# A change to a kernel

A Trainium2 kernel in raw Bass. Each change is traced through the code before it is run; then its result is given, and at the end why.

## The inputs

From the reference program:

~~~python
D_MODEL = 1024
BATCH = 1
SEQ = 256
DEPTH = 2
CHUNK = 64
EPS = 1e-6
NEG_LARGE = -1e30
N_MOD = 6
GLA_HEADS = 4
GLA_DK = 64
GLA_DV = 128
GLA_GATE_RANK = 16
GLA_GATE_NORMALIZER = 16.0
SWA_Q_HEADS = 8
SWA_KV_HEADS = 2
SWA_HEAD_DIM = 64
SWA_WINDOW_CHUNKS = 2
HGRN_HEADS = 4
HGRN_DK = 128
HGRN_DV = 128
N_BRANCHES = 3
BRANCH_WIDTH = 512
D_FF = 2816
N_EXPERTS = 8
TOP_K = 2
D_FF_EXPERT = 3584
MOE_BLOCK = 128
IN_SPLITS = (
    GLA_HEADS * GLA_DK, GLA_HEADS * GLA_DK, GLA_HEADS * GLA_DV, GLA_HEADS * GLA_DV, GLA_GATE_RANK,
    SWA_Q_HEADS * SWA_HEAD_DIM, SWA_KV_HEADS * SWA_HEAD_DIM, SWA_KV_HEADS * SWA_HEAD_DIM,
    HGRN_HEADS * HGRN_DK, HGRN_HEADS * HGRN_DK, HGRN_HEADS * HGRN_DV, HGRN_HEADS * HGRN_DV,
)
D_IN = sum(IN_SPLITS)
kernel_name = 'hybrid_gla_swa_hgrn2_moe_adaln'
_drawn_inputs = setup_inputs
def setup_inputs(seed: int = 0) -> dict:
    key = jax.random.key(seed)
    ks = jax.random.split(key, 24)
    f32 = jnp.float32
    n_dense = (DEPTH + 1) // 2
    n_moe = DEPTH // 2
    def nrm(k, shape, fan_in):
        return jax.random.normal(k, shape, f32) * (fan_in ** -0.5)
    def rnd(k, shape, scale):
        return jax.random.normal(k, shape, f32) * scale
    return {
        'x': jax.random.normal(ks[0], (BATCH, SEQ, D_MODEL), f32),
        'c': jax.random.normal(ks[1], (BATCH, D_MODEL), f32),
        'w_mod': nrm(ks[2], (DEPTH, D_MODEL, N_MOD * D_MODEL), D_MODEL) * 0.5,
        'b_mod': rnd(ks[3], (DEPTH, N_MOD * D_MODEL), 0.02),
        'norm_g': 1.0 + rnd(ks[4], (DEPTH, 4, D_MODEL), 0.05),
        'w_in': nrm(ks[5], (DEPTH, D_MODEL, D_IN), D_MODEL),
        'gla_w_gate': nrm(ks[6], (DEPTH, GLA_GATE_RANK, GLA_HEADS * GLA_DK), GLA_GATE_RANK),
        'gla_b_gate': rnd(ks[7], (DEPTH, GLA_HEADS * GLA_DK), 0.1),
        'gla_norm_g': 1.0 + rnd(ks[8], (DEPTH, GLA_DV), 0.05),
        'swa_sinks': rnd(ks[9], (DEPTH, SWA_Q_HEADS), 1.0),
        'hgrn_lb': rnd(ks[10], (DEPTH, HGRN_HEADS * HGRN_DK), 1.0),
        'hgrn_norm_g': 1.0 + rnd(ks[11], (DEPTH, HGRN_DV), 0.05),
        'w_branch': nrm(ks[12], (DEPTH, N_BRANCHES, BRANCH_WIDTH, D_MODEL), BRANCH_WIDTH),
        'w_merge': nrm(ks[13], (DEPTH, D_MODEL, N_BRANCHES * D_MODEL), D_MODEL),
        'b_merge': rnd(ks[14], (DEPTH, N_BRANCHES * D_MODEL), 0.1),
        'w_out': nrm(ks[15], (DEPTH, D_MODEL, D_MODEL), D_MODEL),
        'ffn_w_gate': nrm(ks[16], (n_dense, D_MODEL, D_FF), D_MODEL),
        'ffn_w_up': nrm(ks[17], (n_dense, D_MODEL, D_FF), D_MODEL),
        'ffn_w_down': nrm(ks[18], (n_dense, D_FF, D_MODEL), D_FF),
        'moe_router': nrm(ks[19], (n_moe, D_MODEL, N_EXPERTS), D_MODEL),
        'moe_w_gate': nrm(ks[20], (n_moe, N_EXPERTS, D_MODEL, D_FF_EXPERT), D_MODEL),
        'moe_w_up': nrm(ks[21], (n_moe, N_EXPERTS, D_MODEL, D_FF_EXPERT), D_MODEL),
        'moe_w_down': nrm(ks[22], (n_moe, N_EXPERTS, D_FF_EXPERT, D_MODEL), D_FF_EXPERT),
    }
def setup_inputs(seed=0):
    import zlib
    import numpy as np
    out = dict(_drawn_inputs(seed))
    spreads = {}
    factors = {}
    for name, (base, spread) in spreads.items():
        noise = np.random.default_rng([zlib.crc32(name.encode()), seed]).standard_normal(out[name].shape)
        drawn = base * np.exp(spread * noise) if base else spread * noise
        out[name] = jnp.asarray(drawn.astype(out[name].dtype))
    for name, factor in factors.items():
        out[name] = (out[name] * factor).astype(out[name].dtype)
    return out
~~~

## The kernel

This version passes the check below. Parts that the changes do not touch are left out, as marked.

~~~python
from contextlib import ExitStack
import concourse.bass as bass
from concourse import mybir
F32 = mybir.dt.float32
F32R = mybir.dt.float32r
BF16 = mybir.dt.bfloat16
I32 = mybir.dt.int32
ALU = mybir.AluOpType
ACT = mybir.ActivationFunctionType
AX = mybir.AxisListType
P = 128
D = 1024
KD = D // P
SEQ = 256
NT = SEQ // P
# ... lines 16 to 20 left out
N_EXP = 8
ITEMS = 12
MAX_OVER = 3
FF = 256
N = 512
# ... lines 26 to 35 left out
U_MOE = U_MIX1 + MIX_UNITS
R_BMOD, R_NORM, R_MERGE, N_ROWS = 0, 24, 40, 52
T_ID, T_ARG = 0, 128
T_F32 = 128 + 9 * 128
# ... lines 40 to 45 stand in the diff
class Chain:
    def __init__(self, eng, sem, base=0):
        self.eng, self.sem, self.n, self.base = eng, sem, 0, base
    def link(self, ins):
        self.n += 1
        ins.then_inc(self.sem, 1)
        self.eng.wait_ge(self.sem, self.base + self.n)
# ... lines 53 to 57 left out
def program(nc, a, out):
    with ExitStack() as ctx:
        def sb(name, shape, dt=F32):
            return ctx.enter_context(nc.sbuf_tensor(name, shape, dt))
        def sem(name):
            return ctx.enter_context(nc.semaphore(name))
# ... lines 64 to 66 left out
        x_hi = sb("x_hi", [P, KD * SEQ], F32R)
        x_lo = sb("x_lo", [P, KD * SEQ], F32R)
        a_hi = sb("a_hi", [P, 2 * SEQ], F32R)
        a_lo = sb("a_lo", [P, 2 * SEQ], F32R)
        r_hi = sb("r_hi", [P, KD * N_EXP], F32R)
        r_lo = sb("r_lo", [P, KD * N_EXP], F32R)
# ... lines 73 to 79 left out
        glr_t = sb("glr_t", [17, SEQ])
        head_gain = sb("head_gain", [P, 2 * P])
        sinks = sb("sinks", [P, DEPTH * 8])
        c_rows = sb("c_rows", [KD, P])
        c_col = sb("c_col", [P, KD])
        mod_col = sb("mod_col", [P, DEPTH * 12, 4])
        s_col = sb("s_col", [P, KD])
        b_col = sb("b_col", [P, KD])
# ... lines 88 to 95 left out
        mem = sb("mem", [P, mem_words])
        ids = sb("ids", [1, 4], I32)
        m_bf = sb("m_bf", [P, NT * N_EXP], BF16)
# ... lines 99 to 111 left out
        work = carve(4096)
# ... lines 113 to 117 left out
        xhat = gates[:, 0:2048]
        e_buf, q_buf, k_buf, p_buf = [work[:, 1024 * i:1024 * i + 1024] for i in range(4)]
        mod_ring = work[:, 0:2048].rearrange("p (s n) -> p s n", n=N)
        mod_acc = work[:, 2048:3072].rearrange("p (s n) -> p s n", n=N)
        lb_row, om_row = work[:, 3072:3584], work[:, 3584:4096]
        h_tmp = mem[:, at[0] - 512 - 4096 - 1024 - 4096 - 1536:][:, 0:1024].rearrange("p (b n) -> p b n", n=512)
        silu_buf, act_buf = v_g[:, 0:512], v_g[:, 512:1024]
        y_acc, y_sb, hg_tmp = ft[:, 0:2048], ft[:, 2048:3072], ft[:, 3072:4096]
        sel, sel_w, sel_t = gate_g[:, 0:256], gate_g[:, 256:512], gate_g[:, 512:768]
        cur = gate_g[:, 768:776]
# ... lines 128 to 133 stand in the diff
        def banks(i, k=1):
            return ps[:, i:i + k, :].rearrange("p b n -> p (b n)")
        s_const = sem("constants_landed")
# ... lines 137 to 153 left out
        s_dch = sem("vector_chain")
        s_cols = sem("modulation_columns")
        s_ach = sem("scalar_chain")
        s_sq = sem("squares_summed")
# ... lines 158 to 160 left out
        s_xupd = sem("x_updated")
# ... lines 162 to 190 left out
        s_qe = sem("q_decayed")
        s_ke = sem("k_decayed")
# ... lines 193 to 201 left out
        s_fact = sem("ff_act")
        s_ftr = sem("ff_act_turned")
        s_fhi = sem("ff_act_hi")
# ... lines 205 to 210 stand in the diff
        s_tope = sem("top_exponent")
        s_rsp = sem("router_split")
        s_ids = sem("item_tables_ready")
        s_selw = sem("sel_w_ready")
        s_sel = sem("sel_ready")
# ... lines 216 to 225 left out
        s_mdch = sem("moe_vector_chain")
# ... lines 227 to 243 left out
        def load_up(sp, u, gate, up, e, j, k0):
            dst = ring[:, u.slot, :].rearrange("p (k n) -> p k n", n=N)
            for half, w in ((0, gate), (1, up)):
                src = w.rearrange("e (k p) f -> e p k f", p=P)[bass.ds(e, 1), :, k0:k0 + 4, bass.ds(j * FF, FF)]
# ... lines 248 to 281 left out
        def product(pe, u, left, acc, width, first, last, k0=0, groups=NT):
# ... lines 283 to 285 left out
            for k in range(4):
                for t in range(groups):
                    hi, lo = left(k0 + k, t)
                    for i, (l, r) in enumerate(((hi, wh), (hi, wl), (lo, wh))):
                        mm = nc.tensor.matmul(acc[t], l, r[:, k, 0:width], start=first and k == 0 and i == 0,
                                              stop=last and k == 3 and i == 2, skip_group_check=True)
            mm.then_inc(s_used, 1)
        def model_left(k, t):
            at = k * SEQ + t * P
            return x_hi[:, at:at + P], x_lo[:, at:at + P]
# ... lines 296 to 306 left out
        ARGS = [("G", p, t) for p in range(2) for t in range(NT)] + [("H", h, t) for h in range(4) for t in range(NT)]
# ... lines 308 to 319 left out
        def q_block(kind, i, t):
            return ft_block((6 if kind == "G" else 10) + i, t)
        def k_block(kind, i, t):
            return ft_block((8 if kind == "G" else 14) + i, t)
# ... lines 324 to 333 left out
        def _(sp):
# ... lines 335 to 391 left out
            with sp.If(over > 0):
                with sp.Fori(0, over) as r:
                    e = sp.value_load(ids[0:1, bass.ds(r + 1, 1)], min_val=0, max_val=N_EXP - 1)
                    ff_units(U_MOE, (r + N_EXP) * MOE_STEPS, wg, wu, wd, e, MOE_STEPS)
            sp.wait_ge(s_xupd, 2 * 2 * NT)
            sp.dma_start(out.rearrange("b (t p) d -> (b p) t d", p=P), x.rearrange("p (t d) -> p t d", d=D)) \
# ... lines 398 to 401 left out
        def _(pool):
            def mod_load(q, l, col, first=False):
                for k in range(KD):
# ... lines 405 to 407 left out
                    pool.dma_start(mod_ring[:, s, :], a["w_mod"][l, k * P:k * P + P, bass.ds(col, N)]) \
                        .then_inc(s_mod[s], 16)
            nc.gpsimd.memset(ones[:], 1.0).then_inc(s_const, 1)
            for l in range(DEPTH):
                if l == 1:
                    pool.wait_ge(s_heads, 2)
                for i, name in enumerate(("gla_norm_g", "hgrn_norm_g")):
                    pool.dma_start(head_gain[:, i * P:i * P + P], a[name][l:l + 1, :].to_broadcast([P, P])) \
                        .then_inc(s_gain, 16)
                if l == 1:
                    pool.wait_ge(s_sd, 6 + 1)
                    pool.dma_start(o_b, a["hgrn_lb"].rearrange("l n -> (l n)").unsqueeze(0).to_broadcast([P, 1024])) \
# ... lines 420 to 424 left out
                for i, (kind, n, t) in enumerate(ARGS):
# ... lines 426 to 430 left out
                        pool.wait_ge(s_sc, l * NR + rounds_before(i))
                    ev = e_buf.rearrange("p (v n) -> p v n", n=P)
                    kv = k_buf.rearrange("p (v n) -> p v n", n=P)
# ... lines 434 to 441 stand in the diff
                src = a["x"] if l == 0 else out
                pool.dma_start(x.rearrange("p (t d) -> p t d", d=D), src.rearrange("b (t p) d -> (b p) t d", p=P)) \
                    .then_inc(s_xre, 16)
                if l == 0:
# ... lines 446 to 448 left out
                    pool.wait_ge(s_xupd, 2 * NT)
                    pool.dma_start(out.rearrange("b (t p) d -> (b p) t d", p=P), x.rearrange("p (t d) -> p t d", d=D)) \
                        .then_inc(s_park, 16)
                if l == 1:
                    pool.wait_ge(s_evd, 24)
                    pool.dma_start(r_raw.rearrange("p (k e) -> p k e", e=N_EXP),
                                   a["moe_router"].rearrange("o (k p) e -> (o p) k e", p=P)).then_inc(s_router, 16)
        @block.scalar
        def _(act):
            ch = Chain(act, s_ach)
# ... lines 459 to 465 left out
            def square(src, t, dst=None):
                if squares[0]:
                    act.wait_ge(s_sq, squares[0])
                nc.scalar.activation(o_b if dst is None else dst, src, ACT.Square, accum_out=ssq[:, t:t + 1]) \
                    .then_inc(s_sq, 1)
# ... lines 471 to 476 stand in the diff
                    act.wait_ge(s_tmp, 4 * n + i + 1)
                    group_hi(h_tmp[:, i % 2, :], x_hi[:, i * 512:i * 512 + 512])
            def copy(dst, src, scale=1.0, fn=ACT.Copy):
                return nc.scalar.activation(dst, src, fn, scale=scale)
            def ff(base, d0, f0, steps, nt, first=None, early=(), behind=None):
# ... lines 482 to 500 left out
                for j, extra in enumerate(early or (None,)):
# ... lines 502 to 513 left out
            nc.scalar.activation(c_col[:], banks(4)[:, 0:KD], ACT.Silu).then_inc(s_cs, 1)
            for l in range(DEPTH):
                base = l * U_MIX1
                end = base + MIX_UNITS
                g_layer = 2 + l * G_LAYER
# ... lines 519 to 526 stand in the diff
                    act.wait_ge(s_lbd, 1)
                    nc.scalar.activation(o_b, o_b, ACT.Exp).then_inc(s_lbe, 1)
                    act.wait_ge(s_park, 16)
                def evac_win(c):
# ... lines 531 to 533 left out
                    for t in range(NT):
                        src = ps[:, pair(c) + t, :]
                        w = slice(t * N, t * N + N)
                        if c == 0:
                            ins = copy(stage_f[:, w], src)
                        elif c == 1:
                            ins = copy(stage_q[:, w], src, fn=ACT.Silu)
                        elif c == 2:
                            copy(stage_g[:, t * N:t * N + 256], src[:, 0:256], scale=0.125)
                            ins = copy(stage_g[:, t * N + 256:t * N + 512], src[:, 256:512])
                        elif c == 3:
                            ins = copy(misc[:, t * 272:t * 272 + 272], src[:, 0:272])
                        elif c == 4:
                            if t == 0:
                                act.wait_ge(s_logf, l + 1)
                            ins = copy(stage_f[:, w], src, scale=0.125)
                        elif c == 5:
                            ins = copy(v_g[:, w], src)
                        elif c == 6:
                            ins = copy(v_h[:, w], src)
                        elif c == 7:
                            ins = copy(gate_g[:, w], src, fn=ACT.Silu)
                        else:
                            ins = copy(gate_h[:, w], src, fn=ACT.Silu)
                        ins.then_inc(s_eva, 1)
# ... lines 559 to 595 left out
                def merge_done(k):
# ... lines 597 to 604 left out
                    if m == 5:
                        act.wait_ge(s_qe, NA * l + NA)
                        act.wait_ge(s_ke, NA * l + NA)
# ... lines 608 to 610 left out
                for i in range(4):
# ... lines 612 to 615 left out
                    nc.scalar.activation(k_buf[:, 0:nb * P], banks(6, 2)[:, 0:nb * P], ACT.Copy).then_inc(s_pt, 1)
# ... lines 617 to 620 left out
                def decay(i):
                    act.wait_ge(s_arg, NA * l + i + 1)
                    if i > 0:
                        act.wait_ge(s_qe, NA * l + i)
                        act.wait_ge(s_ke, NA * l + i)
                    nc.scalar.activation(e_buf, banks(4, 2), ACT.Exp).then_inc(s_exp, 1)
                def out_taken(r):
                    i, j = ROUNDS[r]
                    kind, n, t = ARGS[i]
                    act.wait_ge(s_o, NR * l + r + 1)
                    head = 2 * n + j if kind == "G" else n
                    dst = (o_a if kind == "G" else o_c)[:, t * N + head * P:t * N + head * P + P]
                    nc.scalar.activation(dst, banks(3)[:, (r % 2) * P:(r % 2) * P + P], ACT.Copy).then_inc(s_oe, 1)
                decay(0)
                for i in range(NA):
                    for r in [r for r, (q, _) in enumerate(ROUNDS) if q == i]:
# ... lines 637 to 648 left out
                def branch_hi(bi):
                    g = g_layer + 15 + 2 * bi
                    for i in range(2):
                        act.wait_ge(s_tr, g + i + 1)
                        at = (bi % 2) * 1024 + i * 512
                        group_hi(group_bank(g + i), x_hi[:, at:at + 512])
# ... lines 655 to 662 left out
                for i in range(4):
                    g = g_layer + 21 + i
                    act.wait_ge(s_tr, g + 1)
                    group_hi(group_bank(g), x_hi[:, i * 512:i * 512 + 512])
                sp_.upto(end, end)
                act.wait_ge(s_used, end)
# ... lines 669 to 675 stand in the diff
                    act.wait_ge(s_used, U_MIX1)
                    for t in range(NT):
                        square(banks(4 + 2 * t, 2), t)
                    deviation(5)
            act.wait_ge(s_router, 16)
            nc.scalar.activation(r_hi[:], r_raw, ACT.Copy).then_inc(s_rsp, 1)
            act.wait_ge(s_top, 1)
            nc.scalar.activation(rt[:, 8, 2:4], rt[:, 8, 0:2], ACT.Exp).then_inc(s_tope, 1)
            def hg_hi(n):
                act.wait_ge(s_hg, n)
                nc.scalar.activation(x_hi[:, 0:1024], hg_tmp, ACT.Copy).then_inc(s_hghi, 1)
            act.wait_ge(s_ids, 1)
            items = act.value_load(ids[0:1, 0:1], min_val=0, max_val=MAX_OVER) + N_EXP
# ... lines 689 to 703 left out
            for t in range(NT):
                square(y_acc[:, t * D:t * D + D], t)
            deviation(11)
        @block.vector
        def _(dve):
            ch = Chain(dve, s_dch)
# ... lines 710 to 760 left out
            def norm(n, g0):
# ... lines 762 to 764 left out
                def scaled(i):
                    dve.wait_ge(s_tr, g0 + i + 1)
                    for k in range(2):
                        ins = v.tensor_scalar(h_tmp[:, i % 2, k * SEQ:k * SEQ + SEQ],
# ... lines 769 to 771 left out
                    ins.then_inc(s_tmp, 1)
                def low(i):
                    dve.wait_ge(s_tmp, 4 * n + i + 1)
                    hi = 18 * (n // 2) + (0 if n % 2 == 0 else 14) + i + 1
                    dve.wait_ge(s_ghi, hi)
# ... lines 777 to 787 left out
            def residual(n, y):
                gr = g_rows[:, (n % 2) * D:(n % 2) * D + D]
                for t in range(NT):
# ... lines 791 to 795 left out
                    if t:
                        dve.wait_ge(s_xupd, NT * n + t)
# ... lines 798 to 800 left out
                    v.tensor_tensor(xt, xt, o_b, ALU.add).then_inc(s_xupd, 1)
# ... lines 802 to 853 left out
            for l in range(DEPTH):
# ... lines 855 to 883 left out
                def take_group(i, block):
                    dve.wait_ge(s_tr, gw + i + 1)
                    v.tensor_copy(ft[:, block * SEQ:block * SEQ + 512], group_bank(gw + i)).then_inc(s_free, 1)
                for c in range(N_WIN + 1):
# ... lines 888 to 913 left out
                    if c == 5:
                        dve.wait_ge(s_tr, gw + 7)
                        v.tensor_copy(glr_t[0:16, :], group_bank(gw + 6)[0:16, 0:SEQ]).then_inc(s_free, 1)
# ... lines 917 to 935 left out
                def swa_max(i):
# ... lines 937 to 940 left out
                    for h in range(4):
                        slope = 2.0 ** -(4 * g + h + 1)
                        ins = v.scalar_tensor_tensor(out=e_buf[:, h * 256:h * 256 + w], in0=dist, scalar=-slope,
                                                     in1=swa_bank(h)[:, 0:w], op0=ALU.mult, op1=ALU.add)
                    ins.then_inc(s_sst, 1)
                    dve.wait_ge(s_sst, 4 * l + i + 1)
                    sink = sinks[:, l * 8 + 4 * g:l * 8 + 4 * g + 4]
                    ch.link(v.tensor_reduce(soft[:, 0, :], e_buf.rearrange("p (h w) -> p h w", w=256)[:, :, 0:w],
# ... lines 949 to 952 left out
                def swa_taken(i):
                    g, t = i // 2, i % 2
                    dve.wait_ge(s_so, 4 * l + i + 1)
                    for h in range(4):
                        at = t * N + (4 * g + h) * 64
                        ins = v.tensor_scalar(o_b[:, at:at + 64], banks(3)[:, h * 64:h * 64 + 64],
                                              rden[:, i % 2, h:h + 1], None, ALU.mult)
                    ins.then_inc(s_soe, 1)
# ... lines 961 to 969 left out
                def queries(i):
                    kind, n, t = ARGS[i]
                    dve.wait_ge(s_exp, NA * l + i + 1)
                    if i > 0:
                        dve.wait_ge(s_sc, NR * l + rounds_before(i))
# ... lines 975 to 982 stand in the diff
                        dve.wait_ge(s_psum, NR * l + r)
                    v.tensor_tensor(p_buf, banks(6, 2), tb[:, B_MASK:B_MASK + 1024], ALU.mult).then_inc(s_mask, 1)
                    dve.wait_ge(s_mask, NR * l + r + 1)
# ... lines 986 to 990 left out
                for i in range(NA):
                    for r in [r for r, (q, _) in enumerate(ROUNDS) if q == i]:
# ... lines 993 to 997 left out
                def low_group(g, hi, at):
                    dve.wait_ge(s_ghi, hi0 + hi + 1)
                    v.tensor_tensor(x_lo[:, at:at + 512], group_bank(g), x_hi[:, at:at + 512].bitcast(F32),
# ... lines 1001 to 1004 left out
                def heads(o, gate, which):
# ... lines 1006 to 1011 left out
                    ch.link(v.tensor_tensor(o3, o3, rs[:, 0:8][:, :, None].to_broadcast([P, 8, P]), ALU.mult))
                    ch.link(v.tensor_tensor(o3, o3, gain[:, None, :].to_broadcast([P, 8, P]), ALU.mult))
                    v.tensor_tensor(o, o, gate, ALU.mult).then_inc(s_heads, 1)
                def gated(bi):
                    b = BRANCHES[bi]
                    for n in range(2):
# ... lines 1018 to 1021 left out
                        for t in range(NT):
                            m = merged[:, t * D + n * N:t * D + n * N + N]
# ... lines 1024 to 1027 left out
                            else:
# ... lines 1029 to 1031 left out
                                ins = v.tensor_tensor(m, m, tmp, ALU.add)
                                if bi == 2:
                                    ins.then_inc(s_merged, 1)
                                else:
                                    ch.link(ins)
# ... lines 1037 to 1050 left out
                rstd(6 * l + 3, 8 * l + 4, 2, D)
# ... lines 1052 to 1054 left out
                rstd(6 * l + 4, 8 * l + 6, 2, D)
                norm(2 * l + 1, g_layer + 25)
                if l == 0:
                    ff(U_FFN, 0, 0, FFN_STEPS, NT, mod_steps=8)
                    rstd(5, 8, 2, D)
                    residual(1, lambda t: banks(4 + 2 * t, 2))
            dve.wait_ge(s_rsp, 1)
            v.tensor_tensor(r_lo[:], r_raw, r_hi[:].bitcast(F32), ALU.subtract).then_inc(s_rsp, 1)
            v.memset(y_acc, 0.0)
            v.memset(sel_t, 0.0).then_inc(s_selc, 1)
            lg, eq, one1, lg2, one2, wsel, mem_, pos_m = [rt[:, i, :].rearrange("p (t e) -> p t e", e=N_EXP) for i in range(8)]
            small = rt[:, 9, :]
            rev = rt[:, 10, 0:8]
            over, rank, hot = rt[:, 10, 8:16], rt[:, 11, 0:8], rt[:, 11, 8:16]
            idf = rt[:, 13, 0:4]
            hots = work[:, 1024:1024 + 8 * MAX_OVER].rearrange("p (r e) -> p r e", e=N_EXP)
            prods = work[:, 1088:1088 + 8 * MAX_OVER].rearrange("p (r e) -> p r e", e=N_EXP)
# ... lines 1072 to 1080 stand in the diff
                ch.link(v.tensor_tensor(eq, eq, rev[:, None, :].to_broadcast([P, NT, N_EXP]), ALU.mult))
                ch.link(v.tensor_reduce(small[:, 4:6], eq, AX.X, ALU.max))
                ch.link(v.tensor_tensor(one, eq, bc(small[:, 4:6]), ALU.is_equal))
            choose(lg, one1, 0)
            ch.link(v.scalar_tensor_tensor(out=rt[:, 3, :], in0=rt[:, 2, :], scalar=-3.0e38, in1=rt[:, 0, :],
                                           op0=ALU.mult, op1=ALU.add))
            choose(lg2, one2, 2)
            ch.link(v.tensor_tensor(rt[:, 6, :], rt[:, 2, :], rt[:, 4, :], ALU.add))
            v.tensor_copy(m_bf[:], rt[:, 6, :]).then_inc(s_m, 1)
            v.tensor_tensor(rt[:, 8, 0:2], small[:, 2:4], small[:, 0:2], ALU.subtract).then_inc(s_top, 1)
            dve.wait_ge(s_tope, 1)
            ch.link(v.tensor_scalar(small[:, 6:8], rt[:, 8, 2:4], 1.0, None, ALU.add))
            ch.link(v.reciprocal(small[:, 8:10], small[:, 6:8]))
            ch.link(v.tensor_tensor(small[:, 10:12], small[:, 8:10], rt[:, 8, 2:4], ALU.mult))
# ... lines 1095 to 1098 left out
            ch.link(v.tensor_scalar(rt[:, 7, :], banks(7)[:, 0:16], 1.0, None, ALU.add))
            ch.link(v.tensor_tensor(rt[:, 7, :], rt[:, 7, :], rt[:, 6, :], ALU.mult))
            ch.link(v.tensor_scalar(rt[:, 7, :], rt[:, 7, :], -1.0, None, ALU.add))
            ch.link(v.memset(gate_g[:, 776:824], 0.0))
# ... lines 1103 to 1108 stand in the diff
            for shift in (1, 2, 4):
                a_, b_ = (rank, hot) if shift != 2 else (hot, rank)
                ch.link(v.tensor_tensor(b_[:, shift:8], a_[:, shift:8], a_[:, 0:8 - shift], ALU.add))
                ch.link(v.tensor_copy(b_[:, 0:shift], a_[:, 0:shift]))
            ch.link(v.tensor_tensor(idf[:, 0:1], hot[:, 7:8], over[:, 7:8], ALU.add))
            ch.link(v.tensor_scalar(rt[:, 7, :], rt[:, 7, :], -float(P), None, ALU.add))
            for i in range(MAX_OVER):
                ch.link(v.scalar_tensor_tensor(out=hots[:, i, :], in0=hot, scalar=float(i), in1=over,
                                               op0=ALU.is_equal, op1=ALU.mult))
            ch.link(v.tensor_tensor(prods, hots, iota[:, None, 0:8].to_broadcast([P, MAX_OVER, N_EXP]), ALU.mult))
            ch.link(v.tensor_reduce(idf[:, 1:1 + MAX_OVER], prods, AX.X, ALU.add))
            for t in range(NT):
                for table, source in ((pos_items, pos_m), (w_items, wsel)):
                    ch.link(v.tensor_tensor(prods, hots, source[:, t, None, :].to_broadcast([P, MAX_OVER, N_EXP]),
# ... lines 1123 to 1136 stand in the diff
                    ins = v.tensor_scalar(hg_tmp[:, k * P:k * P + P], banks(6, 2)[:, k * P:k * P + P],
                                          s_col[:, k:k + 1], b_col[:, k:k + 1], ALU.mult, ALU.add)
                ins.then_inc(s_hg, 1)
            def gathered_low(n):
                dve.wait_ge(s_hghi, n)
                v.tensor_tensor(x_lo[:, 0:1024], hg_tmp, x_hi[:, 0:1024].bitcast(F32), ALU.subtract) \
                    .then_inc(s_hglo, 1)
            def add_rows(n, t, bank):
# ... lines 1145 to 1152 stand in the diff
            items = dve.value_load(ids[0:1, 0:1], min_val=0, max_val=MAX_OVER) + N_EXP
            with dve.Fori(0, items) as it:
                mch.base = it * 2
                def first():
                    for t in range(NT):
                        ins = v.tensor_scalar(sel_w[:, t * P:t * P + P], iota, cur[:, t:t + 1], cur[:, 2 + t:3 + t],
                                              ALU.is_equal, ALU.mult)
                    ins.then_inc(s_selw, 1)
                    dve.wait_ge(s_selw, it + 1)
                    current(it + 1)
                    select()
# ... lines 1164 to 1169 left out
            rstd(11, 16, 2, D)
            residual(3, lambda t: y_acc[:, t * D:t * D + D])
        @block.tensor
        def _(pe):
            t_ = nc.tensor
            def row(r):
                return ident[0:N_ROWS, r:r + 1].to_broadcast([N_ROWS, P])
            def mod_sum_col(q, bank=6, slot=0):
# ... lines 1178 to 1180 left out
                for j in range(4):
                    mm = t_.matmul(banks(bank)[:, j:j + 1], mod_acc[:, slot, j * P:j * P + P], ones[:], start=True, stop=True)
                mm.then_inc(s_mps, 1)
            def mod_sum(q):
# ... lines 1185 to 1190 left out
                t_.matmul(banks(7), row(gain), rows[:], start=True, stop=True)
                t_.matmul(banks(6), row(R_BMOD + 12 * l + c), rows[:], start=True, stop=False)
                pe.wait_ge(s_macc, 8 * q + 8)
                t_.matmul(banks(6), ones[:].to_broadcast([P, P]), mod_acc[:, q % 2, :], start=False, stop=True) \
                    .then_inc(s_mps, 1)
            def turn_group(g, blocks):
                if g >= 3:
                    pe.wait_ge(s_free, g - 2)
                for i, src in enumerate(blocks):
                    mm = t_.transpose(group_bank(g)[:, i * P:i * P + P], src, ident)
                mm.then_inc(s_tr, 1)
# ... lines 1202 to 1210 left out
            def ff(base, d0, f0, steps, nt, left, mod_steps=0, first=None, early=()):
# ... lines 1212 to 1216 left out
                def turn(j):
                    pe.wait_ge(s_fact, f0 + j + 1)
                    pe.wait_ge(s_flo, f0 + j)
                    for k in range(2):
                        for t in range(nt):
                            at = (k * nt + t) * P
                            mm = t_.transpose(banks(2)[:, at:at + P], act_buf[:, t * FF + k * P:t * FF + k * P + P], ident)
                    mm.then_inc(s_ftr, 1)
                def down(j, u):
# ... lines 1226 to 1229 left out
                    for k in range(2):
                        for t in range(nt):
                            at = (k * nt + t) * P
                            hi, lo = a_hi[:, at:at + P], a_lo[:, at:at + P]
                            for n in range(2):
                                for lhs, rhs in ((hi, wh), (hi, wl), (lo, wh)):
                                    mm = t_.matmul(ps[:, 4 + 2 * t + n, :], lhs, rhs[:, k, n * N:n * N + N],
                                                   start=False, stop=False, skip_group_check=True)
                    mm.then_inc(s_used, 1)
# ... lines 1239 to 1265 left out
            t_.transpose(banks(4)[:, 0:KD], c_rows[:], ident[0:KD, 0:KD]).then_inc(s_tr, 1)
            pe.wait_ge(s_rows, 48)
            for j in range(4):
                mm = t_.transpose(banks(5)[:, j * N_ROWS:j * N_ROWS + N_ROWS], rows[:, j * P:j * P + P],
                                  ident[0:N_ROWS, 0:N_ROWS])
            mm.then_inc(s_tr, 1)
            for q in range(FIRST_MOD):
                mod_sum(q)
            for l in range(DEPTH):
# ... lines 1275 to 1281 left out
                for c in range(N_WIN):
# ... lines 1283 to 1296 left out
                    if c == 4:
# ... lines 1298 to 1301 left out
                        mm.then_inc(s_tr, 1)
# ... lines 1303 to 1305 left out
                    if c == 5:
# ... lines 1307 to 1314 left out
                        mm.then_inc(s_tr, 1)
# ... lines 1316 to 1327 left out
                def swa_scores(i):
# ... lines 1329 to 1339 left out
                    mm.then_inc(s_ss, 1)
                def swa_turn(i):
# ... lines 1342 to 1345 left out
                    for h in range(4):
                        for kb in range(t + 1):
                            at = (h * (t + 1) + kb) * P
                            mm = t_.transpose(banks(6, 2)[:, at:at + P], q_buf[:, h * 256 + kb * P:h * 256 + kb * P + P],
                                              ident)
                    mm.then_inc(s_st, 1)
                def swa_out(i):
# ... lines 1353 to 1356 left out
                    for h in range(4):
                        for kb in range(t + 1):
                            at = (h * (t + 1) + kb) * P
                            val = misc[:, kb * 272 + 144 + g * 64:kb * 272 + 144 + g * 64 + 64]
                            mm = t_.matmul(banks(3)[:, h * 64:h * 64 + 64], k_buf[:, at:at + P], val,
                                           start=kb == 0, stop=kb == t)
                    mm.then_inc(s_so, 1)
# ... lines 1364 to 1370 left out
                def args(i):
                    kind, n, t = ARGS[i]
# ... lines 1373 to 1382 left out
                    for h in range(2):
                        mm = t_.matmul(ps[:, 4 + h, :], log, tf[:, col + h * N:col + h * N + N], start=True, stop=True)
                    mm.then_inc(s_arg, 1)
                def scores(r):
                    i, j = ROUNDS[r]
                    kind, n, t = ARGS[i]
                    at = rows_of(kind, j)
                    pe.wait_ge(s_qe, NA * l + i + 1)
                    pe.wait_ge(s_ke, NA * l + i + 1)
# ... lines 1392 to 1396 left out
                    kv = k_buf.rearrange("p (v n) -> p v n", n=P)
                    qv = q_buf.rearrange("p (v n) -> p v n", n=P)
                    for v in range(N_LEVELS):
                        t_.matmul(banks(6, 2)[:, v * P:v * P + P], kv[at, t + v, :], qv[at, t + v, :], start=True, stop=True)
                    mm = t_.matmul(banks(6, 2)[:, 7 * P:8 * P], k_block(kind, n, t)[at, :], q_block(kind, n, t)[at, :],
                                   start=True, stop=True)
                    if t == 1:
                        if cross_before(r) > 0:
                            pe.wait_ge(s_px, NX * l + cross_before(r))
                        mm = t_.matmul(banks(2)[:, 0:P], k_cross[at, :], qv[at, 0, :], start=True, stop=True)
                    mm.then_inc(s_sc, 1)
                def out_of(r):
                    i, j = ROUNDS[r]
                    kind, n, t = ARGS[i]
# ... lines 1411 to 1416 left out
                    mm = t_.matmul(dst, p_sum[:, (r % 2) * P:(r % 2) * P + P], val[:, t * N + head * P:t * N + head * P + P],
                                   start=True, stop=t == 0)
                    if t == 1:
                        pe.wait_ge(s_px, NX * l + cross_before(r) + 1)
                        mm = t_.matmul(dst, p_cross, val[:, head * P:head * P + P], start=False, stop=True)
                    mm.then_inc(s_o, 1)
                args(0)
                for i in range(NA):
                    if i < 8:
                        merge(4 + i)
                    for r in [r for r, (q, _) in enumerate(ROUNDS) if q == i]:
# ... lines 1428 to 1439 left out
                def branch_product(bi):
                    pe.wait_ge(s_free, g_layer - 1 + 15 + 2 * bi + 2)
                    for n in range(2):
# ... lines 1443 to 1448 left out
                        left = lambda k, t: (x_hi[:, (bi % 2) * 1024 + k * SEQ + t * P:(bi % 2) * 1024 + k * SEQ + t * P + P],
                                             x_lo[:, (bi % 2) * 1024 + k * SEQ + t * P:(bi % 2) * 1024 + k * SEQ + t * P + P])
# ... lines 1451 to 1456 left out
                for i in range(4):
                    turn_group(g_layer + 21 + i, [merged[:, t * D + k * P:t * D + k * P + P] for k in (2 * i, 2 * i + 1)
                                                  for t in range(NT)])
                pe.wait_ge(s_free, g_layer - 1 + 25)
                for n in range(2):
                    acc = [ps[:, 2 * n + t, :] for t in range(NT)]
                    product(pe, Unit(base + 36 + 2 * n), model_left, acc, N, True, False, 0)
                    product(pe, Unit(base + 37 + 2 * n), model_left, acc, N, False, True, 4)
                norm_groups(2 * l + 1, g_layer + 25)
                pe.wait_ge(s_free, g_layer - 1 + 29)
                if l == 0:
# ... lines 1468 to 1479 stand in the diff
            m0, m1 = m_bf[:, 0:8], m_bf[:, 8:16]
            t_.matmul(banks(7)[:, 0:8], tri, m0, start=True, stop=True)
            t_.matmul(banks(7)[:, 8:16], one, m0, start=True, stop=False)
            t_.matmul(banks(7)[:, 8:16], tri, m1, start=False, stop=True)
            t_.matmul(banks(7)[:, 16:24], one, m0, start=True, stop=False)
            t_.matmul(banks(7)[:, 16:24], one, m1, start=False, stop=True).then_inc(s_pos, 1)
            def gather(n, half):
                pe.wait_ge(s_sel, n)
                for k in range(4 * half, 4 * half + 4):
                    for t in range(NT):
                        mm = t_.matmul(banks(6, 2)[:, k * P:k * P + P], xhat[:, t * D + k * P:t * D + k * P + P],
                                       sel[:, t * P:t * P + P], start=t == 0, stop=t == NT - 1)
                if half:
# ... lines 1493 to 1502 stand in the diff
            def scatter(n, t, bank):
                for h in range(2):
                    mm = t_.matmul(ps[:, bank + h, :], sel_t[:, t * P:t * P + P], y_sb[:, h * N:h * N + N],
                                   start=True, stop=True)
                mm.then_inc(s_scat, 1)
            with pe.Fori(0, items) as it:
# ... lines 1509 to 1515 left out
                def third():
                    pe.wait_ge(s_selw, it + 1)
                    for t in range(NT):
                        mm = t_.transpose(banks(3)[:, t * P:t * P + P], sel_w[:, t * P:t * P + P], ident)
                    mm.then_inc(s_selt, 1)
                    pe.wait_ge(s_yadd, 2 * it + 2)
                    gather(it + 2, 0)
                pe.wait_ge(s_hglo, it + 1)
                ff(U_MOE, it * MOE_STEPS, it * MOE_STEPS + FFN_STEPS, MOE_STEPS, 1, item_left, first=first,
                   early=(None, second, third, lambda: gather(it + 2, 1), None))
# ... lines 1526 to 1532 left out
def shape_tables():
# ... lines 1534 to 1536 left out
    for v in range(N_LEVELS):
# ... lines 1538 to 1553 left out
def kernel(**inputs):
# ... lines 1555 to 1562 left out
    for name, arr in given.items():
        arrays[f"in_{name}_dram"] = arr
        args[name] = nc.dram_tensor(f"in_{name}_dram", arr.shape, _mybir.dt.from_np(arr.dtype),
                                    kind="ExternalInput").ap()
# ... lines 1567 to 1570 left out
~~~

## The check

Each version is built for the chip and then run in the instruction-level simulator with its race detector on. The run must end, and the outputs must be finite and agree with the reference within bounds. A version can fail by a data race, a semaphore race, a deadlock, NaN or inf, wrong values, a read of memory that it has not written, or a refusal by the build. The simulator fills memory that was never written with NaN and refuses most reads of bytes that still belong to an earlier tile. The race detector takes semaphore waits and drains, with what follows from them, as order. Queue order serves between TensorE's matmuls and transposes, except in the row-tile case below; on another engine it does not order a compute instruction's write after an earlier compute instruction's read, whatever the distance. It also counts as data races, when nothing orders them, two engines on one PSUM bank and 32-partition quadrant, reads included; two matmuls from different row tiles of one tiling mode into one bank and quadrant; and two Pool instructions in which different Q7 cores both read or both write the same 16 partitions, the cores being counted from each operand's start partition. A wait on an engine's compute instruction covers its earlier compute instructions. Most reads of SBUF or PSUM bytes last written under another tensor's name are refused, padding included.

## Change 1, to the kernel above

~~~diff
--- before.py
+++ after.py
@@ -40,6 +40,7 @@
 B_MASK, B_DIST, B_TRI, B_IOTA, B_ONES, B_ZERO = 0, 1024, 1408, 1536, 1664, 1792
 T_BF16 = 1920
 N_LEVELS = 7
+POOL_LEVELS = 4
 FIRST_MOD = 4
 MOD_UNITS = 2 * FIRST_MOD
 NEVER = 1e33
@@ -128,6 +129,7 @@
         pos_items = gate_g[:, 776:776 + 2 * ITEMS].rearrange("p (i t) -> p i t", t=NT)
         w_items = gate_g[:, 800:800 + 2 * ITEMS].rearrange("p (i t) -> p i t", t=NT)
         r_raw = misc[:, 0:64]
+        logit_rows = work[0:N_EXP, 1152:1152 + SEQ]
         rt = work[:, 0:1024].rearrange("p (i n) -> p i n", n=16)
         ident = tf[:, T_ID:T_ID + P]
         ps = ctx.enter_context(nc.psum_tensor("ps", [P, 8, N], F32))
@@ -205,6 +207,7 @@
         s_flo = sem("ff_act_lo")
         s_y = sem("y_taken")
         s_logit = sem("logits_ready")
+        s_lrow = sem("logit_rows_copied")
         s_m = sem("choice_ready")
         s_pos = sem("positions_ready")
         s_top = sem("top_difference")
@@ -434,8 +437,9 @@
                     key = k_block(kind, n, t)
                     if t == 0:
                         nc.gpsimd.tensor_tensor(k_cross, ev[:, 7, :], key, ALU.mult)
-                    nc.gpsimd.tensor_tensor(kv[:, t:t + 7, :], ev[:, t:t + 7, :],
-                                            key[:, None, :].to_broadcast([P, 7, P]), ALU.mult).then_inc(s_ke, 1)
+                    nc.gpsimd.tensor_tensor(kv[:, t:t + POOL_LEVELS, :], ev[:, t:t + POOL_LEVELS, :],
+                                            key[:, None, :].to_broadcast([P, POOL_LEVELS, P]), ALU.mult) \
+                        .then_inc(s_ke, 1)
                 pool.wait_ge(s_heads, 2 * l + 2)
                 if l == 1:
                     pool.wait_ge(s_park, 16)
@@ -471,6 +475,8 @@
                 squares[0] += 1
             def norm(n, r):
                 for t in range(NT):
+                    if n > 0:
+                        act.wait_ge(s_xupd, NT * (n - 1) + t + 1)
                     square(x[:, t * D:t * D + D], t)
                 deviation(r)
                 for i in range(4):
@@ -519,8 +525,6 @@
                 sp_.n = base
                 if l == 0:
                     act.wait_ge(s_xin, 16)
-                else:
-                    act.wait_ge(s_xupd, 2 * NT)
                 sp_.upto(base + 2, end)
                 norm(2 * l, 6 * l)
                 if l == 1:
@@ -669,7 +673,6 @@
                 for t in range(NT):
                     square(ps[:, t:4:2, :], t, o_b.rearrange("p (a n) -> p a n", n=N))
                 deviation(6 * l + 3)
-                act.wait_ge(s_xupd, (2 * l + 1) * NT)
                 norm(2 * l + 1, 6 * l + 4)
                 if l == 0:
                     ff(U_FFN, 0, 0, FFN_STEPS, NT)
@@ -975,8 +978,12 @@
                     lv = 7 + t
                     ev = e_buf.rearrange("p (v n) -> p v n", n=P)[:, 0:lv, :]
                     qv = q_buf.rearrange("p (v n) -> p v n", n=P)[:, 0:lv, :]
-                    v.tensor_tensor(qv, ev, q_block(kind, n, t)[:, None, :].to_broadcast([P, lv, P]), ALU.mult) \
-                        .then_inc(s_qe, 1)
+                    v.tensor_tensor(qv, ev, q_block(kind, n, t)[:, None, :].to_broadcast([P, lv, P]), ALU.mult)
+                    rest = slice(t + POOL_LEVELS, t + N_LEVELS)
+                    v.tensor_tensor(k_buf.rearrange("p (v n) -> p v n", n=P)[:, rest, :],
+                                    e_buf.rearrange("p (v n) -> p v n", n=P)[:, rest, :],
+                                    k_block(kind, n, t)[:, None, :].to_broadcast([P, N_LEVELS - POOL_LEVELS, P]),
+                                    ALU.mult).then_inc(s_qe, 1)
                 def mask_sum(r):
                     dve.wait_ge(s_sc, NR * l + r + 1)
                     if r > 0:
@@ -1072,9 +1079,19 @@
             iota = tb[:, B_IOTA:B_IOTA + P]
             def bc(col):
                 return col[:, :, None].to_broadcast([P, NT, N_EXP])
+            mch = Chain(dve, s_mdch)
+            def current(i):
+                mch.link(v.tensor_copy(cur[:, 0:2].rearrange("p (o t) -> p o t", o=1), pos_items[:, bass.ds(i, 1), :]))
+                mch.link(v.tensor_copy(cur[:, 2:4].rearrange("p (o t) -> p o t", o=1), w_items[:, bass.ds(i, 1), :]))
+            def select():
+                for t in range(NT):
+                    ins = v.tensor_scalar(sel[:, t * P:t * P + P], iota, cur[:, t:t + 1], None, ALU.is_equal)
+                ins.then_inc(s_sel, 1)
             ch.link(v.tensor_scalar(rev, iota[:, 0:8], -1.0, 8.0, ALU.mult, ALU.add))
             dve.wait_ge(s_logit, 1)
-            ch.link(v.tensor_copy(rt[:, 0, :], banks(6)[:, 0:16]))
+            v.tensor_copy(logit_rows, banks(6)[0:N_EXP, 0:SEQ]).then_inc(s_lrow, 1)
+            dve.wait_ge(s_logit, 2)
+            ch.link(v.tensor_copy(rt[:, 0, :], banks(7)[:, 0:16]))
             def choose(src, one, m):
                 ch.link(v.tensor_reduce(small[:, m:m + 2], src, AX.X, ALU.max))
                 ch.link(v.tensor_tensor(eq, src, bc(small[:, m:m + 2]), ALU.is_equal))
@@ -1103,6 +1120,8 @@
             for t in range(NT):
                 ch.link(v.tensor_copy(pos_items[:, 0:8, t], pos_m[:, t, :]))
                 ch.link(v.tensor_copy(w_items[:, 0:8, t], wsel[:, t, :]))
+            current(0)
+            select()
             ch.link(v.tensor_scalar(over, banks(7)[:, 16:24], float(P), None, ALU.is_gt))
             ch.link(v.memset(rt[:, 11:16, :], 0.0))
             ch.link(v.tensor_copy(rank[:, 1:8], over[:, 0:7]))
@@ -1123,14 +1142,6 @@
                                             ALU.mult))
                     ch.link(v.tensor_reduce(table[:, 8:8 + MAX_OVER, t], prods, AX.X, ALU.add))
             v.tensor_copy(ids[:], idf[0:1, :]).then_inc(s_ids, 1)
-            mch = Chain(dve, s_mdch)
-            def current(i):
-                mch.link(v.tensor_copy(cur[:, 0:2].rearrange("p (o t) -> p o t", o=1), pos_items[:, bass.ds(i, 1), :]))
-                mch.link(v.tensor_copy(cur[:, 2:4].rearrange("p (o t) -> p o t", o=1), w_items[:, bass.ds(i, 1), :]))
-            def select():
-                for t in range(NT):
-                    ins = v.tensor_scalar(sel[:, t * P:t * P + P], iota, cur[:, t:t + 1], None, ALU.is_equal)
-                ins.then_inc(s_sel, 1)
             def gathered(n):
                 dve.wait_ge(s_gat, n)
                 for k in range(KD):
@@ -1145,8 +1156,6 @@
                 dve.wait_ge(s_scat, 2 * n + t + 1)
                 y = y_acc[:, t * D:t * D + D]
                 v.tensor_tensor(y, y, banks(bank, 2), ALU.add).then_inc(s_yadd, 1)
-            current(0)
-            select()
             gathered(1)
             gathered_low(1)
             dve.wait_ge(s_ids, 1)
@@ -1468,12 +1477,16 @@
                     ff(U_FFN, 0, 0, FFN_STEPS, NT, model_left, mod_steps=8)
                     pe.wait_ge(s_xupd, 2 * NT)
             pe.wait_ge(s_rsp, 2)
+            for k in range(KD):
+                hi, lo = x_hi[:, k * SEQ:k * SEQ + SEQ], x_lo[:, k * SEQ:k * SEQ + SEQ]
+                for i, (lhs, rhs) in enumerate(((r_hi, hi), (r_lo, hi), (r_hi, lo), (r_lo, lo))):
+                    mm = t_.matmul(banks(6)[0:N_EXP, 0:SEQ], lhs[:, k * 8:k * 8 + 8], rhs,
+                                   start=k == 0 and i == 0, stop=k == KD - 1 and i == 3)
+            mm.then_inc(s_logit, 1)
+            pe.wait_ge(s_lrow, 1)
             for t in range(NT):
-                for k in range(KD):
-                    hi, lo = model_left(k, t)
-                    for i, (lhs, rhs) in enumerate(((hi, r_hi), (hi, r_lo), (lo, r_hi), (lo, r_lo))):
-                        mm = t_.matmul(banks(6)[:, t * 8:t * 8 + 8], lhs, rhs[:, k * 8:k * 8 + 8],
-                                       start=k == 0 and i == 0, stop=k == KD - 1 and i == 3)
+                mm = t_.transpose(banks(7)[:, t * 8:t * 8 + 8], logit_rows[:, t * P:t * P + P],
+                                  ident[0:N_EXP, 0:N_EXP])
             mm.then_inc(s_logit, 1)
             pe.wait_ge(s_m, 1)
             tri, one = tb[:, B_TRI:B_TRI + P], tb[:, B_ONES:B_ONES + P]
@@ -1493,10 +1506,10 @@
                     mm.then_inc(s_gat, 1)
             def item_left(k, t):
                 return x_hi[:, k * P:k * P + P], x_lo[:, k * P:k * P + P]
+            gather(1, 0)
+            gather(1, 1)
             pe.wait_ge(s_ids, 1)
             items = pe.value_load(ids[0:1, 0:1], min_val=0, max_val=MAX_OVER) + N_EXP
-            gather(1, 0)
-            gather(1, 1)
             for h in range(2):
                 mm = t_.matmul(ps[:, 4 + h, :], tb[:, B_ZERO:B_ZERO + P], tb[:, B_MASK:B_MASK + N], start=True, stop=True)
             mm.then_inc(s_yzero, 1)
~~~

### Trace

1. The hunks in order.
 - H1: constant `POOL_LEVELS = 4`.
 - H2: `logit_rows = work[0:8, 1152:1408]`.
 - H3: new semaphore `s_lrow`.
 - H4: Pool writes 4 levels of `k_buf` instead of 7 and increments `s_ke`.
 - H5: ACT `norm` waits on `s_xupd` per `t`, before each `square`.
 - H6, H7: the two whole-layer waits on `s_xupd` in ACT are removed.
 - H8: DVE `queries` writes the other 3 levels of `k_buf`; `s_qe` moves to this second instruction.
 - H9, H11, H12: `mch`, `current` and `select` move up; `current(0)` and `select()` now run before `over` is computed.
 - H10 and the first PE hunk: logits are formed as `[8, 256]` in bank 6, copied to `logit_rows`, then transposed into bank 7; `s_logit` counts 1, then 2.
 - Last hunk: `gather(1, 0)` and `gather(1, 1)` run before the wait on `s_ids`.

2. H4 and H8, coverage. For `t=0` Pool writes levels 0..3 and DVE has `rest = slice(4, 7)`, levels 4..6. For `t=1` Pool writes 1..4 and DVE 5..7. Together these are the old 7 levels. Level 7 ends at column 1024, the end of `k_buf`. The bytes of the two engines are disjoint.

3. H8, order. Could DVE overwrite `k_buf` while PE still reads it? For `i>0`, `dve.wait_ge(s_sc, NR * l + rounds_before(i))` covers the earlier score matmuls. For `i=0`, DVE waits on `s_exp`; ACT incremented it after `s_arg`, which PE's `args(0)` raised. That matmul follows `swa_out` in the printed PE order, so the attention reads of `k_buf` are complete. ACT's own writes of `k_buf` precede its Exp. The consumer `scores` waits on both `s_qe` and `s_ke`. `decay(i)` also waits on both before it rewrites `e_buf`, and a wait on the second DVE instruction covers the first. `k_block` lies in `ft`, filled by `take_group` on DVE; the printed self-wait `dve.wait_ge(s_sst, 4 * l + i + 1)` in `swa_max` comes later on the same engine and covers those copies, as far as the printed order shows. This closes.

4. H5 to H7, counts. `residual(n)` raises `s_xupd` to `2n + 1` after `t=0` and `2n + 2` after `t=1`. ACT `norm(1)` waits for 1, then 2. `norm(2)` waits for 3, then 4; the removed wait was `2 * NT` = 4. `norm(3)` waits for 5, then 6; the removed wait was 6. For `n=0` there is no wait, and `s_xin` serves. As far as the reads of `x` go, each half is read after its own update.

5. H5, the other operand. What does `square(x[:, t * D:t * D + D], t)` write? With no `dst` the line is `nc.scalar.activation(o_b if dst is None else dst, src, ACT.Square, ...)`, so ACT writes all 1024 columns of `o_b`. In `residual`, the DVE ends each `t` with `v.tensor_tensor(xt, xt, o_b, ALU.add).then_inc(s_xupd, 1)`. The line `if t: dve.wait_ge(s_xupd, NT * n + t)` stands before the second use. `o_b` is therefore DVE's staging area for both trips, whole width each time.

 By hand, layer 0, `residual(0)`: DVE finishes `t=0`, `s_xupd` = 1. DVE passes its wait for 1, and its `t=1` trip ends by reading `o_b` in the add. ACT `norm(1)`, `t=0`, now waits only for `s_xupd >= 1`, then writes `o_b` with squares of `x`. Its only other printed wait is on its own `s_sq`. So an ACT write of `o_b` and DVE's `t=1` read of it have no order.

 Could an omitted line of `residual` order them? Such a line would make DVE `t=1` wait for ACT's square of `t=0`. In the passing version that square waited for `s_xupd` = 2, which DVE raises only after `t=1`, so that wait would have deadlocked. The omitted lines are unchanged, hence no such wait exists. In the other direction, ACT's only edge from DVE here is value 1, raised before trip 1. The removed `act.wait_ge(s_xupd, (2 * l + 1) * NT)` was what covered this. This is a data race on SBUF, with the contents of `o_b` at stake. The same pattern recurs in `norm(2)` and `norm(3)`.

6. H2 and H10. `logit_rows` takes columns 1152..1407 of `work`; `rt` ends at 1024, `hots` covers 1024..1047 and `prods` 1088..1111. No overlap. The matmul has `lhsT` `[128, 8]`, moving `[128, 256]` and output `[8, 256]` fp32, 1 KiB in one bank: legal. All four hi/lo products are kept. The output is indexed by expert and position; the transposes of `[8, 128]` with `ident[0:8, 0:8]` give `[128, 8]` per `t`, the old layout. PE waits `s_lrow >= 1` before reading the copy and DVE waits `s_logit >= 2` before reading bank 7. Positions are written to bank 7 only after `s_m`, which follows DVE's logit copy. This closes.

7. H9 and H11. `current(0)` reads `pos_items` and `w_items` entry 0 after linked copies. `cur` is columns 768..775, clear of the tables from 776. The later `rt[:, 7, :]` shift by -128 does not touch entry 0. `mch` has still made two links before the loop, so its numbering is unchanged. The values are sound.

8. H11 with the last hunk: which banks does `gather(1, ...)` write? `banks(6, 2)[:, k * P:...]` puts k = 0..3 in bank 6 and k = 4..7 in bank 7. PE waits `s_sel >= 1`, and no longer `s_ids`. DVE now issues `select()`, which raises `s_sel`, and only afterwards `ch.link(v.tensor_scalar(over, banks(7)[:, 16:24], float(P), None, ALU.is_gt))`. `gather(1, 1)` writes columns 0..511 of bank 7, the counts in 16..23 among them, on all four quadrants. No wait puts DVE's read before it. Issue order on DVE does not help, because PE follows `s_sel`, raised by an earlier DVE instruction. The Trainium skill's page "PSUM — Partial Sum Buffer" also treats a TensorE write beside a VectorE read in one bank and quadrant as a collision. This is a second unordered pair, and it may spoil `over` too.

9. Weighing. Two faults, both unordered accesses on every schedule: `o_b` between ACT's early square and DVE's second residual trip, and bank 7 between `gather(1, 1)` and the `over` read. The `o_b` pair is met first, already in layer 0. Wrong values could follow from either, but the race detector names the missing order itself. The waits all have producers with matching counts, so no deadlock is expected. The forecast is a data race.

Verdict before the run: it fails with a data race (chance of passing: 3 in 100).

### Result

The version failed with a data race.

~~~text
RaceCondition: Single-core race (core 0)
WRITE(mem) without proper synchronization with prior op WRITE(mem) which is DVE instruction #358, but this WRITE is only synchronized with DVE instructions through #357.
Prior Instruction I-2926 : DVE TensorScalarPtr wait:S[x_updated]>=1 out=[dt.float32@mem_set+17184:[[22816, 128], [1, 1024]]] in=[dt.float32@ps_set+512:[[4096, 128], [1024, 2], [1, 512]], dt.float32@rs_set+1:[[8, 128], [1, 1]], dt.float32@mem_set+2048:[[22816, 128], [1, 1024]]] op0=AluOpType.mult reverse0=False op1=AluOpType.mult reverse1=False apply_transpose=False is_tensor_scalar_addr=False is_scalar_tensor_tensor=True is_tensor_tensor_scan=False negate_second_output=False  update:S[vector_chain]++1
Current Instruction I-1362 : ACT Activation wait:S[squares_summed]>=4 out=[dt.float32@mem_set+17184:[[22816, 128], [1, 1024]], dt.float32@ssq_set:[[16, 128], [1, 1]]] in=[dt.float32@mem_set:[[22816, 128], [1, 1024]], 0, 1, 0] func=ActivationFunctionType.Square  update:S[squares_summed]++1
~~~

## Trying a fix

Step 5 found it: DVE #358 (I-2926) writes `o_b` at `mem_set+17184` in `residual(0)`, `t=1`; ACT I-1362, fifth square, overwrites it. The square must wait for both trips. Step 8's bank 7 pair needs `over` read before `select()` raises `s_sel`.

~~~diff
--- before.py
+++ after.py
@@ -477,5 +477,5 @@
                 for t in range(NT):
                     if n > 0:
-                        act.wait_ge(s_xupd, NT * (n - 1) + t + 1)
+                        act.wait_ge(s_xupd, NT * n)
                     square(x[:, t * D:t * D + D], t)
                 deviation(r)
@@ -1121,7 +1121,7 @@
                 ch.link(v.tensor_copy(pos_items[:, 0:8, t], pos_m[:, t, :]))
                 ch.link(v.tensor_copy(w_items[:, 0:8, t], wsel[:, t, :]))
+            ch.link(v.tensor_scalar(over, banks(7)[:, 16:24], float(P), None, ALU.is_gt))
             current(0)
             select()
-            ch.link(v.tensor_scalar(over, banks(7)[:, 16:24], float(P), None, ALU.is_gt))
             ch.link(v.memset(rt[:, 11:16, :], 0.0))
             ch.link(v.tensor_copy(rank[:, 1:8], over[:, 0:7]))
~~~

Waits for 2, 4 and 6 put each norm's first square after both residual trips, and DVE raises all three counts without that square. The linked `over` read now precedes `s_sel`, so `gather(1, 1)` follows it. The number of links is unchanged. The remaining risk is a later race hidden by the first, perhaps in the weight split that now precedes the layer 1 wait. A pass is likely. Chance of passing: 86 in 100.

The patched version passed the check.

The pass, in the simulator and not on a chip, confirms that waits for 2, 4 and 6 close the `o_b` race. The patch cures it but gives up the fifth hunk's early start: the `t=0` square again waits for both residual trips. The split before the layer 1 wait stays. No run tested the `over` hunk alone. The forecast's "weight split" guesses at left-out lines of `sp_.upto`.

## Why change 1 failed

The Trainium skill, "Trainium Architecture — The Big Picture", calls unsynchronized access to the same memory a real hazard. That rule, with the code's waits, decides the case. Before the change, `act.wait_ge(s_xupd, (2 * l + 1) * NT)` protected the `o_b` default of `square` in this place.

A chip is likely harmed too (not run): the squares can land between DVE's product and `v.tensor_tensor(xt, xt, o_b, ALU.add)`, which spoils `x`.

The trace in hindsight. The forecast of a data race was right, and step 5 decided it. It stressed DVE's read in the add, while the message names the earlier DVE write in the same trip. Both lack order after value 1 of `s_xupd`.

Step 1 mislabels hunks. "H9, H11, H12" omits the tenth, which holds the early `current(0)` and `select()`. "H10 and the first PE hunk" is wrong for the logit copy, which is in the ninth. Step 8's "H11 with the last hunk" should name the tenth. The headings of steps 6 and 7 carry the same slip: "H2 and H10" should name the ninth hunk and the first PE hunk beside the second, and "H9 and H11" should name the ninth and the tenth.

Step 8's bank 7 pair was a second fault by the code, though no message names it. The patched version lacks it. Step 3 leaned partly on left-out order for `ft`, and also for `swa_out`, of which only the definition is printed and not the calls; the pass raises no objection.

To carry over. When a wait for a whole update is split into waits per part so that an engine starts early, check the scratch operand that it writes as well as the data that it reads: here the early count covered `x` but not `o_b`. When a wait is moved behind new work, list which reads it had covered, as with `s_ids` and the `over` read.
